# A change to a kernel

A Trainium2 kernel in raw Bass. Each change is traced through the code before it is run; then its result is given, and at the end why.

## The inputs

From the reference program:

~~~python
D_MODEL = 1024
BATCH = 1
SEQ = 256
DEPTH = 1
DEC_BATCH = 8
DEC_SEQ = 1
PAST_LEN = 2048
PAGE_SIZE = 128
N_META = 16
RET_HEADS = 4
RET_DK = 128
RET_DV = 256
RET_QK = RET_HEADS * RET_DK
RET_V = RET_HEADS * RET_DV
CHUNK = 128
LEAD_PAD = (-N_META) % CHUNK
ROPE_BASE = 10000.0
POOL_WINDOWS = (2, 4, 8, 16)
POOL_GROUPS = 4
POOL_GROUP_DIM = D_MODEL // 8
POOL_WIDTH = POOL_GROUPS * POOL_GROUP_DIM
POOL_BUF = max(POOL_WINDOWS) - 1
N_EXPERTS = 32
TOP_K = 4
D_FF = D_MODEL
SWIGLU_LIMIT = 7.0
SWIGLU_ALPHA = 1.702
MOE_BLOCK = 128
EPS = 1e-6
IN_WIDTHS = (RET_QK, RET_QK, RET_V, RET_V, POOL_WIDTH, D_MODEL, D_MODEL)
IN_TOTAL = sum(IN_WIDTHS)
IN_SPLITS = tuple(int(s) for s in np.cumsum(IN_WIDTHS)[:-1])
kernel_name = "gated_retention_pool_moe_step"
_drawn_inputs = setup_inputs
def setup_inputs(seed: int = 0) -> dict:
    key = jax.random.key(seed)
    ks = jax.random.split(key, 24)
    f32 = jnp.float32
    nrm = lambda k, shape, s: jax.random.normal(k, shape, f32) * s
    return {
        "x_prompt": nrm(ks[0], (BATCH, SEQ, D_MODEL), 1.0),
        "x_sample": nrm(ks[1], (DEC_BATCH, DEC_SEQ, D_MODEL), 1.0),
        "state_ret": nrm(ks[2], (DEPTH, DEC_BATCH, RET_HEADS, RET_DK, RET_DV), 0.5),
        "state_pool": nrm(ks[3], (DEPTH, DEC_BATCH, POOL_BUF, POOL_WIDTH), 1.0),
        "meta_tokens": nrm(ks[4], (N_META, D_MODEL), 1.0),
        "norm_mix": 1.0 + nrm(ks[5], (DEPTH, D_MODEL), 0.05),
        "w_in": nrm(ks[6], (DEPTH, D_MODEL, IN_TOTAL), D_MODEL ** -0.5),
        "ret_gn": 1.0 + nrm(ks[7], (DEPTH, RET_V), 0.05),
        "pool_w": nrm(ks[8], (DEPTH, POOL_GROUPS, POOL_GROUP_DIM, POOL_GROUP_DIM), POOL_GROUP_DIM ** -0.5),
        "pool_scale": 1.0 + nrm(ks[9], (DEPTH, POOL_WIDTH), 0.05),
        "w_ret_branch": nrm(ks[10], (DEPTH, RET_V, D_MODEL), RET_V ** -0.5),
        "w_pool_branch": nrm(ks[11], (DEPTH, POOL_WIDTH, D_MODEL), POOL_WIDTH ** -0.5),
        "w_out": nrm(ks[12], (DEPTH, D_MODEL, D_MODEL), D_MODEL ** -0.5),
        "norm_ffn": 1.0 + nrm(ks[13], (DEPTH, D_MODEL), 0.05),
        "w_router": nrm(ks[14], (DEPTH, D_MODEL, N_EXPERTS), D_MODEL ** -0.5),
        "b_router": nrm(ks[15], (DEPTH, N_EXPERTS), 0.01),
        "w_gate_up": nrm(ks[16], (DEPTH, N_EXPERTS, D_MODEL, 2 * D_FF), D_MODEL ** -0.5),
        "b_gate_up": nrm(ks[17], (DEPTH, N_EXPERTS, 2 * D_FF), 0.02),
        "w_down": nrm(ks[18], (DEPTH, N_EXPERTS, D_FF, D_MODEL), D_FF ** -0.5),
        "b_down": nrm(ks[19], (DEPTH, N_EXPERTS, D_MODEL), 0.02),
        "norm_final": 1.0 + nrm(ks[20], (D_MODEL,), 0.05),
    }
def setup_inputs(seed=0):
    import zlib
    import numpy as np
    out = dict(_drawn_inputs(seed))
    spreads = {}
    factors = {'b_gate_up': 5.648, 'b_down': 6.54}
    for name, (base, spread) in spreads.items():
        noise = np.random.default_rng([zlib.crc32(name.encode()), seed]).standard_normal(out[name].shape)
        drawn = base * np.exp(spread * noise) if base else spread * noise
        out[name] = __import__('jax').numpy.asarray(drawn.astype(out[name].dtype))
    for name, factor in factors.items():
        out[name] = (out[name] * factor).astype(out[name].dtype)
    return out
~~~

## The kernel

This version passes the check below. Parts that the changes do not touch are left out, as marked.

~~~python
from contextlib import ExitStack
import numpy as np
import concourse.bass as bass
from concourse import mybir
F32 = mybir.dt.float32
F32R = mybir.dt.float32r
I32 = mybir.dt.int32
U32 = mybir.dt.uint32
ALU = mybir.AluOpType
ACT = mybir.ActivationFunctionType
AX = mybir.AxisListType
P = 128
D = 1024
KD = D // P
NPR, NS, NM = 256, 8, 16
NT = NPR + NS
# ... lines 17 to 21 left out
NE = 32
TOPK = 4
CAP = 64
NPASS = -(-NT // CAP)
NPAIR = NE // 2
# ... lines 27 to 30 left out
UNIT = 2048
SLOT = 2 * UNIT
RING = 6
KC = KD // 2
# ... lines 35 to 44 stand in the diff
N_IN = len(PROJ)
T_POOL, T_YB, T_YA, T_OUT, T_END = 44, 48, 56, 64, 72
AUX_BANKS = {}
AUX_AFTER = {n: [] for n in range(-1, T_END)}
# ... lines 49 to 73 left out
    last = 0
# ... lines 75 to 132 left out
def build(nc, ins, outs):
# ... lines 134 to 136 left out
    with ExitStack() as ctx:
        def sem(name):
            return ctx.enter_context(nc.semaphore(name))
        mixer_only = ExitStack()
        def sb(name, n, dt=F32, where=ctx):
            return where.enter_context(nc.sbuf_tensor(name, [P, n], dt))
# ... lines 143 to 145 left out
        def slot(s):
            return ring[:, s * SLOT:(s + 1) * SLOT]
# ... lines 148 to 169 left out
        ident, ones = const("ident"), const("ones")
        z_T = sb("z_T", KD * NT).rearrange("p (k t) -> p k t", k=KD)
        y_T = z_T
# ... lines 173 to 188 left out
        ffn_pairs = small[:, 128:136]
# ... lines 190 to 230 left out
        x_T = sb("x_T", KD * P).rearrange("p (k j c) -> p k j c", k=KD, j=2)
        act_T = sb("act_T", 2 * KD * CAP).rearrange("p (j k c) -> p j k c", j=2, k=KD)
        h_raw = sb("h_raw", 2 * D).rearrange("p (j f) -> p j f", j=2)
        hg, hu, hs = (sb(n, KD * CAP).rearrange("p (m c) -> p m c", m=KD) for n in ("hg", "hu", "hs"))
        out_hi, out_lo = sb("out_hi", D, F32R), sb("out_lo", D, F32R)
        one_hot, pair_hot, gated = (sb(n, 3 * P).rearrange("p (t j c) -> p t j c", t=3, j=2)
                                    for n in ("one_hot", "pair_hot", "gated"))
        w_final = sb("w_final", D)
# ... lines 239 to 248 stand in the diff
        def y_tok(t):
            return banks((0, 2, 6)[t], 2)
        Y_HALVES = [(n, t) for n in range(2) for t in (2, 0, 1)]
        x_in = [sem(f"x_in{t}") for t in range(3)]
        ident_in, consts_in, rows_in, hist_in, misc_in, final_in = (
            sem(n) for n in ("ident_in", "consts_in", "rows_in", "hist_in", "misc_in", "final_in"))
        wmix_in = [sem(f"wmix_in{s}") for s in range(MIX_SLOTS)]
        state_in = [sem(f"state_in{s}") for s in range(4)]
        state_out = [sem(f"state_out{s}") for s in range(4)]
        expert_in = [sem(f"expert_in{s}") for s in range(RING)]
# ... lines 259 to 276 left out
        dve_step, act_step, pool_step = sem("dve_step"), sem("act_step"), sem("pool_step")
        used, half_done = sem("used"), sem("half_done")
        one_hot_ready, pair_hot_ready, gated_ready, gathered, x_ready = (
            sem(n) for n in ("one_hot_ready", "pair_hot_ready", "gated_ready", "gathered", "x_ready"))
        raw_ready, hidden_turned, hidden_took, silu_ready, act_ready = (
            sem(n) for n in ("raw_ready", "hidden_turned", "hidden_took", "silu_ready", "act_ready"))
        gate_biased, gate_clipped, up_clipped = sem("gate_biased"), sem("gate_clipped"), sem("up_clipped")
        down_half, out_ready, out_split, hot_ready = (sem(n) for n in ("down_half", "out_ready", "out_split", "hot_ready"))
# ... lines 285 to 291 stand in the diff
        class Steps:
            def __init__(self, eng, s):
                self.eng, self.s, self.n, self.base = eng, s, 0, 0
            def __call__(self, ins):
# ... lines 296 to 301 left out
            if n < T_YB:
                eng.wait_ge(act_took, n + 1)
            else:
                eng.wait_ge(dve_took, n - T_YB + 1)
# ... lines 306 to 337 stand in the diff
            w_in = ins["w_in"].rearrange("l (k p) n -> p (l k) n", p=P)
            w_pb = ins["w_pool_branch"].rearrange("l (k p) n -> p (l k) n", p=P)
            w_ret = ins["w_ret_branch"].rearrange("l (k p) n -> p (l k) n", p=P)
            w_out = ins["w_out"].rearrange("l (k p) n -> p (l k) n", p=P)
            for t in range(2):
                sp.dma_start(tok[:, t, :], x_prompt[0, t * P:(t + 1) * P, :]).then_inc(x_in[t], 16)
            sp.wait_ge(cleared, 2)
            sp.dma_start(tok[0:NS, 2, :], x_sample.rearrange("b s d -> (b s) d")).then_inc(x_in[2], 16)
            sp.dma_start(tok[NS:NS + NM, 2, :], meta).then_inc(x_in[2], 16)
            def mix_chunk(i):
# ... lines 348 to 352 left out
                if kind == "in":
                    cols = PROJ[c] * P
                    src = w_in[:, :, cols:cols + 2 * P]
                    dst = dst.rearrange("p (k n) -> p k n", k=KD)
                elif kind == "pb":
                    src = w_pb[:, :, c * 512:c * 512 + 512]
                    dst = dst.rearrange("p (k n) -> p k n", k=PG)
                else:
                    src = (w_ret if kind == "ret" else w_out)[:, :, c * 256:c * 256 + 256]
# ... lines 362 to 370 left out
            for s in range(4):
                sp.wait_ge(state_out[s], 32)
            sp.wait_ge(stored, 16 * 3)
            for s in range(2, 4):
                load_chunk(sp, HEAD, None, s)
            for i in range(C_PB, len(CHUNKS)):
                mix_chunk(i)
            for s in range(2):
                sp.wait_ge(tile_done, last_tile(len(CHUNKS) - MIX_SLOTS + 2 * s + 1) + 1)
# ... lines 380 to 400 stand in the diff
            sp.wait_ge(y_out, 16 * 3)
            sp.wait_ge(stored, 16 * 3)
            sp.wait_ge(ret_out, 16)
            for s in range(4):
                sp.wait_ge(state_out[s], 32)
        @block.gpsimd
        def _(pool):
# ... lines 408 to 438 left out
            for g, w in enumerate(WINDOWS):
                pool.wait_ge(act_took, P0 + g + 1)
                src, lag = p_ext[:, g], 1
                for i in range(g + 1):
# ... lines 443 to 446 left out
                    src, lag = dst, 2 * lag
# ... lines 448 to 487 left out
        def _(pe):
            mm = pe.matmul
            def aux(a):
# ... lines 491 to 493 left out
                kind, bank = a[0], AUX_BANKS[a][0]
                if kind == "v":
                    j = a[1]
                    pe.wait_ge(act_took, V0 + j + 1)
                    src = v_T[:, j % 2]
# ... lines 499 to 501 left out
                elif kind == "k":
                    j = a[1]
                    pe.wait_ge(roped, j + 1)
                    src = k_T[:, j]
# ... lines 506 to 571 left out
            def add_logits(d):
                pe.wait_ge(dve_took, T_OUT + d - T_YB + 1)
                for t in (0, 2, 1):
                    c0, n = TILES[t]
# ... lines 576 to 666 left out
            mm(psum[:, 2, 0:3 * NE], before, chosen.rearrange("p t e -> p (t e)"), start=True, stop=False)
            mm(psum[:, 2, NE:3 * NE].rearrange("p (t e) -> p t e", t=2), ones, chosen[:, 0:1].broadcast_to([P, 2, NE]),
               start=False, stop=False)
            mm(psum[:, 2, 2 * NE:3 * NE], ones, chosen[:, 1], start=False, stop=True).then_inc(placed, 1)
            keep_busy(3, 1)
            def count_tokens():
# ... lines 673 to 686 stand in the diff
                    x = x_T[:, 2 * k + i, 1 - j]
                    gate, up = (slot(s)[:, i * UNIT + a + n * 512:i * UNIT + a + (n + 1) * 512] for a in (0, D))
                    first, final = k == 0 and i == 0, k == KC - 1 and i == 1
                    mm(psum[0:CAP, 2 * j + n], x, gate, start=first, stop=final)
                    last = mm(psum[CAP:P, 2 * j + n], x, up, start=first, stop=final)
                    if final and n == 0:
# ... lines 693 to 711 stand in the diff
                    if m % 4 == 0:
                        pe.wait_ge(raw_ready, 2 * NE * r + 4 * p + 2 * j + 1 + m // 4)
                    f0 = m // 2 * 2 * P + m % 2
                    last = pe.transpose(psum[:, 6 + m // 4, (m % 4) * P:(m % 4 + 1) * P],
                                        h_raw[:, j, f0:f0 - m % 2 + 2 * P:2], ident)
                last.then_inc(hidden_turned, 1)
            def gather(r, g, half, bank):
                if half == 0:
                    pe.wait_ge(one_hot_ready, GATHERS * r + g + 1)
                for k in range(4 * half, 4 * half + 4):
                    d0 = k // 2 * 2 * P + k % 2
                    for t in range(3):
                        last = mm(psum[:, bank + half, (k % 4) * P:(k % 4 + 1) * P],
                                  normed[:, t, d0:d0 - k % 2 + 2 * P:2],
                                  one_hot[:, t].rearrange("p j c -> p (j c)"), start=t == 0, stop=t == 2)
                last.then_inc(gathered, 1)
# ... lines 728 to 732 left out
            def turn_gated(r, p, bank):
                pe.wait_ge(gated_ready, NPAIR * r + p + 1)
                for t in range(3):
                    last = pe.transpose(psum[:, bank, t * P:(t + 1) * P], gated[:, t].rearrange("p j c -> p (j c)"), ident)
                last.then_inc(gated_turned, 1)
            def scatter(r, s, tiles, bias=False):
                for d in tiles:
                    if d >= 2:
                        pe.wait_ge(y_added, ADDS * r + KD * s + d)
                    o, c = psum[:, 6 + d % 2, 0:NT], slice(d * P, (d + 1) * P)
                    if bias:
                        mm(o, b_dn[0:NE, c], g_b[0:NE, :], start=True, stop=True).then_inc(scattered, 1)
                    else:
                        mm(o, out_hi[:, c], hot_T[:, :], start=True, stop=False)
                        mm(o, out_lo[:, c], hot_T[:, :], start=False, stop=True).then_inc(scattered, 1)
            def turn_y(t):
# ... lines 749 to 759 stand in the diff
            def one_pass(r, known=None):
                if known is None:
                    pe.wait_ge(xn_ready, 3)
                gather(r, 0, 0, 4)
                gather(r, 0, 1, 4)
                if known is None:
# ... lines 766 to 772 stand in the diff
                turn_hidden(r, 0, 0)
                gather(r, 1, 0, 0)
                gather(r, 1, 1, 0)
                pe.wait_ge(g_b_ready, r + 1)
                for c in range(KC, 2 * KC):
                    if c == KC + 1:
# ... lines 779 to 828 stand in the diff
                with pe.Fori(0, NPASS - 1) as past:
                    r = past + 1
# ... lines 831 to 843 stand in the diff
            A = nc.scalar.activation
            act_e.dma_start(consts[:, 0:EARLY], ins["consts"][:, 0:EARLY]).then_inc(ident_in, 16)
            for o, name, n in ((0, "norm_mix", 8), (8, "ret_gn", 8), (16, "pool_scale", 4), (20, "norm_ffn", 8)):
                act_e.dma_start(rows[o:o + n, 0:P], ins[name].rearrange("l (a p) -> (l a) p", p=P)).then_inc(rows_in, 16)
            act_e.wait_ge(cleared, 1)
            step(A(small[:, 1:2], small[:, 0:1], ACT.Sqrt))
            for t in range(3):
                act_e.wait_ge(x_in[t], 32 if t == 2 else 16)
# ... lines 852 to 905 left out
            def exponents():
                act_e.wait_ge(neg_ready, 1)
                for t, (_, n) in enumerate(TILES):
                    A(expd[0:n, t], logits[0:n, t], ACT.Exp, bias=neg_top[0:n, t:t + 1]).then_inc(exp_ready, 1)
                A(sumsq[0:1, 0:1], sumsq[0:1, 0:1], ACT.Silu).then_inc(out_split, 1)
            def take_hidden(r, p, j, last):
                act_e.wait_ge(half_done, NE * r + 2 * p + j + 1)
                nc.scalar.copy(h_raw[:, j, 0:512], psum[:, 2 * j]).then_inc(raw_ready, 1)
                act_e.wait_ge(used, last + 1)
                nc.scalar.copy(h_raw[:, j, 512:D], psum[:, 2 * j + 1]).then_inc(raw_ready, 1)
# ... lines 916 to 930 stand in the diff
            def one_pass(r, known=None):
                if known is None:
# ... lines 933 to 958 stand in the diff
                c = slice(n * 512, (n + 1) * 512)
                act_e.wait_ge(y_full, i + 1)
                A(y_squares[t][0:rows_n, c], y_tok(t)[0:rows_n, c], ACT.Square,
                  accum_out=y_sums[0:rows_n, 3 * n + t:3 * n + t + 1]).then_inc(y_sq, 1)
            act_e.wait_ge(y_summed, 1)
            A(rms, y_sum, ACT.Sqrt, bias=const("eps")[:, 0:1], scale=1.0 / D).then_inc(y_rms, 1)
            act_e.wait_ge(y_rstd, 1)
            A(normed[0:NS, 2], normed[0:NS, 2], ACT.Copy, scale=rstd[0:NS, 2:3]).then_inc(y_s_ready, 1)
# ... lines 967 to 969 left out
        def _(dve):
            V = nc.vector
            step = Steps(dve, dve_step)
            def aux(a):
                i = AUX_AT[a]
                dve.wait_ge(aux_done, i + 1)
                kind, bank = a[0], AUX_BANKS[a][0]
# ... lines 977 to 1149 left out
            def choose_first():
                V.tensor_tensor(one_hot[:, :, 1], iota[:, :, 0], place[:, :, 1:2].broadcast_to([P, 3, CAP]),
                                ALU.is_equal).then_inc(one_hot_ready, 1)
            def take_x(r, g, bank):
                for half in range(2):
                    k = slice(4 * half, 4 * half + 4)
                    dve.wait_ge(gathered, 2 * GATHERS * r + 2 * g + 1 + half)
                    V.tensor_tensor(x_T[:, k].rearrange("p k j c -> p k (j c)"),
# ... lines 1158 to 1163 stand in the diff
                    dve.wait_ge(gathered, 2 * GATHERS * r + 1 + half)
                    V.tensor_tensor(x_T[:, k, 1], psum[:, 4 + half].rearrange("p (k j c) -> p k j c", k=4, j=2)[:, :, 1],
                                    ffn_pairs[:, k].rearrange("p (k c) -> p k c", c=1).broadcast_to([P, 4, CAP]),
                                    ALU.mult).then_inc(x_ready, 1)
            dve.wait_ge(zeroed, 7)
            choose_first()
            for t, (_, n) in enumerate(TILES):
                last = V.tensor_scalar(neg_top[0:n, t:t + 1], top[0:n, t, 0:1], -1.0, None, ALU.mult)
# ... lines 1172 to 1192 left out
            V.tensor_tensor(gates[:, :, :], gates[:, :, :],
                            gate_rec.rearrange("p (t a) -> p t a", a=1).broadcast_to([P, 3, NE]),
                            ALU.mult).then_inc(gates_ready, 1)
            dve.wait_ge(gates_ready, 1)
            V.tensor_scalar(gates_s[:, :, :], gates[:, :, :], 1.0 / ALPHA, None, ALU.mult).then_inc(y_added, 1)
            dve.wait_ge(y_added, 1)
            def bias(e, m0):
                return b_gu[:, bass.ds(e, 1), m0:m0 + KD].rearrange("p a (m c) -> p (a m) c", c=1).broadcast_to(
                    [P, KD, CAP])
# ... lines 1202 to 1216 stand in the diff
                V.tensor_tensor(gated, pair_hot, gates_s[:, :, bass.ds(2 * p, 2)].rearrange(
                    "p t (j c) -> p t j c", c=1).broadcast_to([P, 3, 2, CAP]), ALU.mult).then_inc(gated_ready, 1)
            def before_silu(r, p, j):
                e, n = 2 * p + j, NE * r + 2 * p + j
                turned = banks(6, 2).rearrange("p (m s c) -> p m s c", m=KD, s=2)
                dve.wait_ge(hidden_turned, n + 1)
                V.tensor_tensor(hg, turned[:, :, 0], bias(e, 0), ALU.add).then_inc(gate_biased, 1)
                V.tensor_tensor(hu, turned[:, :, 1], bias(e, KD), ALU.add).then_inc(hidden_took, 1)
                dve.wait_ge(gate_biased, n + 1)
# ... lines 1226 to 1236 stand in the diff
                    V.tensor_tensor(y_T[:, d], y_T[:, d], psum[:, 6 + d % 2, 0:NT], ALU.add).then_inc(y_added, 1)
            def load_passes():
                dve.wait_ge(passes_ready, 1)
                return dve.value_load(passes_i[0:1, 0:1], min_val=1, max_val=NPASS)
            def one_pass(r, known=None):
# ... lines 1242 to 1268 stand in the diff
                with dve.Fori(0, NPASS - 1) as past:
                    r = past + 1
                    with dve.If(passes > r):
                        V.tensor_scalar(place[:, :, :], place[:, :, :], float(CAP), None, ALU.subtract).then_inc(
                            place_ready, 1)
# ... lines 1274 to 1280 stand in the diff
            for i, (n, t) in enumerate(Y_HALVES):
                rows_n = TILES[t][1]
                c = slice(n * 512, (n + 1) * 512)
                dve.wait_ge(y_sq, i + 1)
                if i == 5:
                    V.tensor_tensor(y_sum, y_sums[:, 0:3], y_sums[:, 3:6], ALU.add).then_inc(y_summed, 1)
                V.tensor_tensor(normed[0:rows_n, t, c], y_tok(t)[0:rows_n, c], w_final[0:rows_n, c], ALU.mult).then_inc(
# ... lines 1288 to 1310 left out
~~~

## The check

Each version is built for the chip and then run in the instruction-level simulator with its race detector on. The run must end, and the outputs must be finite and agree with the reference within bounds. A version can fail by a data race, a semaphore race, a deadlock, NaN or inf, wrong values, a read of memory that it has not written, or a refusal by the build. The simulator fills memory that was never written with NaN and refuses most reads of bytes that still belong to an earlier tile.

## Change 1, to the kernel above

~~~diff
--- before.py
+++ after.py
@@ -35,10 +35,10 @@
 HEAD = [(0, "gu", k) for k in range(KC)] + [(1, "gu", k) for k in range(KC)]
 DOWN = [(0, "dn", q) for q in range(KC)]
 BODY = [(0, "gu", k) for k in range(KC)] + DOWN + [(1, "gu", k) for k in range(KC)]
-TAIL = DOWN
-PASS = len(HEAD) + (NPAIR - 1) * len(BODY) + len(TAIL)
+LAST = HEAD + DOWN + [(1, "dn", q) for q in range(KC)]
+PASS = len(HEAD) + (NPAIR - 2) * len(BODY) + len(LAST)
 assert PASS % RING == 0 and len(BODY) % RING == 0
-ADDS = KD * (NPAIR + 1)
+ADDS = KD * (NPAIR - 1)
 GATHERS = NPAIR + 1
 V0, K0, Q0, P0, G0, GA0, GB0 = 0, 8, 12, 16, 20, 28, 36
 PROJ = [*range(8, 16), *range(4, 8), *range(0, 4), *range(24, 28), *range(16, 24), *range(28, 36), *range(36, 44)]
@@ -239,10 +239,13 @@
         b_dn = sb("b_dn", D)
         g_T = sb("g_T", NT)
         g_b = sb("g_b", NT)
-        hot_T = sb("hot_T", NT, F32R)
-        slot_gate = sb("slot_gate", 4)[:, 0:1]
-        out_sq = sb("out_sq", D)
+        hot_T, hot_last = (sb(n, NT, F32R) for n in ("hot_T", "hot_last"))
+        slot_gates = sb("slot_gates", 4)
+        slot_gate, slot_gate_last = (slot_gates[:, i:i + 1] for i in range(2))
+        out_sq = sb("out_sq", D)[:, :]
         y_squares = (h_raw[:, 0], h_raw[:, 1], out_sq)
+        y_rows = y_squares
+        act_last = out_sq.rearrange("p (j k c) -> p j k c", j=2, k=KD)
         psum = ctx.enter_context(nc.psum_tensor("psum", [P, 8, 512], F32))
         def banks(a, n=1):
             return psum[:, a:a + n].rearrange("p b c -> p (b c)")
@@ -285,7 +288,8 @@
         gates_turned, g_T_ready, g_b_ready, scattered, y_added = (
             sem(n) for n in ("gates_turned", "g_T_ready", "g_b_ready", "scattered", "y_added"))
         gated_turned = sem("gated_turned")
-        bias_in = sem("bias_in")
+        bias_in, last_in = sem("bias_in"), sem("last_in")
+        y_whole, y_kept, y_returned, y_restored = (sem(n) for n in ("y_whole", "y_kept", "y_returned", "y_restored"))
         ffn_in, b_gu_in, gates_ready = (sem(n) for n in ("ffn_in", "b_gu_in", "gates_ready"))
         y_full, y_sq, y_summed, y_weighted, y_rms, y_rstd, y_ready, y_s_ready = (
             sem(n) for n in ("y_full", "y_sq", "y_summed", "y_weighted", "y_rms", "y_rstd", "y_ready", "y_s_ready"))
@@ -306,32 +310,40 @@
         TILES = ((0, P), (P, P), (2 * P, NS))
         gu_w = ins["w_gate_up"].rearrange("l e (k p i) f -> (l e) p k (i f)", p=P, i=2)
         dn_w = ins["w_down"].rearrange("l e (k p i) f -> (l e) p k (i f)", p=P, i=2)
-        def chunk_slot(p, c):
-            return (c if p is None else len(HEAD) + c) % RING
-        def chunk_number(r, p, c):
-            if p is None:
+        def chunk_slot(chunks, c):
+            return (c if chunks is HEAD else len(HEAD) + c) % RING
+        def chunk_number(r, chunks, p, c):
+            if chunks is HEAD:
                 return PASS * r + c
             return PASS * r + len(BODY) * (p - 1) + len(HEAD) + c
-        def counts(chunks, p, s):
-            return sum(32 if chunk[1] == "dn" else 16 for c, chunk in enumerate(chunks) if chunk_slot(p, c) == s)
-        def chunk_there(r, p, c):
-            s = chunk_slot(p, c)
-            head, body, tail = counts(HEAD, None, s), counts(BODY, 1, s), counts(TAIL, NPAIR, s)
-            whole = (head + body * (NPAIR - 1) + tail) * r
-            if p is None:
-                return whole + counts(HEAD[:c + 1], None, s)
-            return whole + head + body * (p - 1) + counts(BODY[:c + 1] if p is not NPAIR else TAIL[:c + 1], 1, s)
+        def counts(chunks, n, s):
+            return sum(32 if chunks[c][1] == "dn" else 16 for c in range(n) if chunk_slot(chunks, c) == s)
+        def chunk_there(r, chunks, p, c):
+            s = chunk_slot(chunks, c)
+            head, body, final = (counts(chunk, len(chunk), s) for chunk in (HEAD, BODY, LAST))
+            whole = (head + body * (NPAIR - 2) + final) * r
+            if chunks is HEAD:
+                return whole + counts(HEAD, c + 1, s)
+            return whole + head + body * (p - 1) + counts(chunks, c + 1, s)
         def load_chunk(sp, chunks, p, c):
             j, part, k = chunks[c]
-            s = chunk_slot(p, c)
-            e = 2 * (0 if p is None else p) + j
+            s = chunk_slot(chunks, c)
             if part == "gu":
+                e = 2 * (0 if chunks is HEAD else p) + j
                 src = gu_w[bass.ds(e, 1), :, k, :].rearrange("a p f -> p (a f)")
                 sp.dma_start(slot(s), src).then_inc(expert_in[s], 16)
+                return
+            e = 2 * (p - 1 + j)
+            if chunks is not LAST or c < len(LAST) - 1:
+                for i in range(2):
+                    src = dn_w[bass.ds(e + i, 1), :, k, :].rearrange("a p f -> p (a f)")
+                    sp.dma_start(slot(s)[:, i * UNIT:(i + 1) * UNIT], src).then_inc(expert_in[s], 16)
             else:
-                for i in range(2):
-                    src = dn_w[bass.ds(e - 2 + i, 1), :, k, :].rearrange("a p f -> p (a f)")
-                    sp.dma_start(slot(s)[:, i * UNIT:(i + 1) * UNIT], src).then_inc(expert_in[s], 16)
+                for f in range(2):
+                    for i in range(2):
+                        o = i * UNIT + f * D
+                        src = dn_w[bass.ds(e + i, 1), :, k, f * D:(f + 1) * D].rearrange("a p f -> p (a f)")
+                        sp.dma_start(slot(s)[:, o:o + D], src).then_inc(last_in if f else expert_in[s], 16)
         block = ctx.enter_context(nc.Block())
         @block.sync
         def _(sp):
@@ -380,21 +392,21 @@
                 load_chunk(sp, HEAD, None, 4 + s)
             def stream(r, chunks, p, first=0):
                 for c in range(first, len(chunks)):
-                    sp.wait_ge(used, chunk_number(r, p, c) - RING + 1)
+                    sp.wait_ge(used, chunk_number(r, chunks, p, c) - RING + 1)
                     load_chunk(sp, chunks, p, c)
             stream(0, HEAD, None, RING)
-            with sp.Fori(1, NPAIR) as p:
+            with sp.Fori(1, NPAIR - 1) as p:
                 stream(0, BODY, p)
             sp.wait_ge(passes_ready, 1)
             passes = sp.value_load(passes_i[0:1, 0:1], min_val=1, max_val=NPASS)
-            stream(0, TAIL, NPAIR)
+            stream(0, LAST, NPAIR - 1)
             with sp.If(passes > 1):
                 with sp.Fori(1, NPASS) as r:
                     with sp.If(passes > r):
                         stream(r, HEAD, None)
-                        with sp.Fori(1, NPAIR) as p:
+                        with sp.Fori(1, NPAIR - 1) as p:
                             stream(r, BODY, p)
-                        stream(r, TAIL, NPAIR)
+                        stream(r, LAST, NPAIR - 1)
             for t in range(2):
                 sp.wait_ge(y_ready, t + 1)
                 sp.dma_start(y_prompt[0, t * P:(t + 1) * P, :], normed[:, t, :]).then_inc(y_out, 16)
@@ -673,14 +685,14 @@
                 for t in range(3):
                     last = mm(psum[:, 3, 0:NE], ones, chosen[:, t], start=t == 0, stop=t == 2)
                 last.then_inc(totals_done, 1)
-            def use_gate_up(r, p, c, j, half):
-                k = BODY[c][2] if p is not None else HEAD[c][2]
-                e = 2 * (0 if p is None else p) + j
-                s = chunk_slot(p, c)
+            def use_gate_up(r, chunks, p, c, j, half):
+                k = chunks[c][2]
+                e = 2 * p + j
+                s = chunk_slot(chunks, c)
                 if half == 0:
                     if k % 2 == 0:
                         pe.wait_ge(x_ready, 2 * GATHERS * r + e + 1 + j + k // 2)
-                    pe.wait_ge(expert_in[s], chunk_there(r, p, c))
+                    pe.wait_ge(expert_in[s], chunk_there(r, chunks, p, c))
                 order = [(i, n) for n in range(2) for i in range(2)] if k == KC - 1 else [(i, n) for i in range(2)
                                                                                           for n in range(2)]
                 for i, n in order[2 * half:2 * half + 2]:
@@ -693,19 +705,41 @@
                         last.then_inc(half_done, 1)
                 if half == 1:
                     last.then_inc(used, 1)
-            def use_down(r, p, c):
-                q = BODY[c][2] if p is not NPAIR else TAIL[c][2]
-                s = chunk_slot(p, c)
-                pe.wait_ge(expert_in[s], chunk_there(r, p, c))
+            def down_rows(s, hidden, q, f, n):
+                for j in range(2):
+                    w = slot(s)[:, j * UNIT + f * D + n * 512:j * UNIT + f * D + (n + 1) * 512]
+                    last = mm(psum[j * CAP:(j + 1) * CAP, 4 + n], hidden[:, j, 2 * q + f], w, start=q == 0 and f == 0,
+                              stop=q == KC - 1 and f == 1)
+                if q == KC - 1 and f == 1 and n == 0:
+                    last.then_inc(down_half, 1)
+                return last
+            def use_down(r, chunks, p, c):
+                q = chunks[c][2]
+                s = chunk_slot(chunks, c)
+                pe.wait_ge(expert_in[s], chunk_there(r, chunks, p, c))
                 order = [(f, n) for n in range(2) for f in range(2)] if q == KC - 1 else [(f, n) for f in range(2)
                                                                                           for n in range(2)]
                 for f, n in order:
-                    for j in range(2):
-                        w = slot(s)[:, j * UNIT + f * D + n * 512:j * UNIT + f * D + (n + 1) * 512]
-                        last = mm(psum[j * CAP:(j + 1) * CAP, 4 + n], act_T[:, j, 2 * q + f], w,
-                                  start=q == 0 and f == 0, stop=q == KC - 1 and f == 1)
-                    if q == KC - 1 and f == 1 and n == 0:
-                        last.then_inc(down_half, 1)
+                    last = down_rows(s, act_T, q, f, n)
+                last.then_inc(used, 1)
+            def use_last_down(r, c):
+                p = NPAIR - 1
+                q = LAST[c][2]
+                s = chunk_slot(LAST, c)
+                if q == 0:
+                    pe.wait_ge(expert_in[s], chunk_there(r, LAST, p, c))
+                    for n in range(2):
+                        pe.wait_ge(out_split, 2 * NPAIR * r + 2 * p + n)
+                        for f in range(2):
+                            last = down_rows(s, act_last, q, f, n)
+                else:
+                    for f in range(2):
+                        if f == 0:
+                            pe.wait_ge(expert_in[s], chunk_there(r, LAST, p, c))
+                        elif q == KC - 1:
+                            pe.wait_ge(last_in, 32 * r + 32)
+                        for n in range(2):
+                            last = down_rows(s, act_last, q, f, n)
                 last.then_inc(used, 1)
             def turn_hidden(r, p, j):
                 for m in range(KD):
@@ -749,11 +783,19 @@
                 c0, n = TILES[t]
                 for d in range(KD):
                     mm(y_tok(t)[0:n, d * P:(d + 1) * P], y_T[:, d, c0:c0 + n], ident, start=d % 4 == 0, stop=False)
-            def top_up(n, t):
+            def top_up(n, t, hot, final):
                 c0, rows_n = TILES[t]
                 o, c = y_tok(t)[0:rows_n, n * 512:(n + 1) * 512], slice(n * 512, (n + 1) * 512)
-                mm(o, hot_T[:, c0:c0 + rows_n], out_hi[:, c], start=False, stop=False)
-                return mm(o, hot_T[:, c0:c0 + rows_n], out_lo[:, c], start=False, stop=True)
+                mm(o, hot[:, c0:c0 + rows_n], out_hi[:, c], start=False, stop=False)
+                return mm(o, hot[:, c0:c0 + rows_n], out_lo[:, c], start=False, stop=final)
+            def y_back(past):
+                pe.wait_ge(y_kept, 3 * past + 3)
+                for d in range(KD):
+                    if d >= 2:
+                        pe.wait_ge(y_restored, KD * past + d - 1)
+                    for t, (c0, n) in enumerate(TILES):
+                        last = pe.transpose(psum[:, 4 + d % 2, c0:c0 + n], y_rows[t][0:n, d * P:(d + 1) * P], ident[0:n, 0:n])
+                    last.then_inc(y_returned, 1)
             def load_passes():
                 pe.wait_ge(passes_ready, 1)
                 return pe.value_load(passes_i[0:1, 0:1], min_val=1, max_val=NPASS)
@@ -766,7 +808,7 @@
                     count_tokens()
                 for c in range(KC):
                     for half in range(2):
-                        use_gate_up(r, None, c, 0, half)
+                        use_gate_up(r, HEAD, 0, c, 0, half)
                     if c == 2:
                         turn_gates(r)
                 pe.wait_ge(y_added, ADDS * r + 1)
@@ -779,50 +821,77 @@
                         pe.wait_ge(bias_in, 16)
                         pe.wait_ge(hidden_took, NE * r + 1)
                     for half in range(2):
-                        use_gate_up(r, None, c, 1, half)
+                        use_gate_up(r, HEAD, 0, c, 1, half)
                         if KC + 1 <= c < KC + 3:
                             d = 4 * (c - KC - 1) + 2 * half
                             scatter(r, 0, (d, d + 1), bias=True)
-                with pe.Fori(1, NPAIR) as p:
+                with pe.Fori(1, NPAIR - 1) as p:
                     for c in range(KC):
                         for half in range(2):
-                            use_gate_up(r, p, c, 0, half)
+                            use_gate_up(r, BODY, p, c, 0, half)
                             if c == 2:
                                 gather(r, p + 1, half, 2)
                         if c == 0:
                             pe.wait_ge(y_added, ADDS * r + KD * p + 1)
                             turn_hidden(r, p - 1, 1)
                     pe.wait_ge(act_ready, NE * r + 2 * p)
-                    use_down(r, p, KC)
+                    use_down(r, BODY, p, KC)
                     turn_hidden(r, p, 0)
-                    use_down(r, p, KC + 1)
-                    use_down(r, p, KC + 2)
+                    use_down(r, BODY, p, KC + 1)
+                    use_down(r, BODY, p, KC + 2)
                     turn_gated(r, p - 1, 0)
-                    use_down(r, p, KC + 3)
+                    use_down(r, BODY, p, KC + 3)
                     pe.wait_ge(hot_ready, NPAIR * r + p)
                     for c in range(2 * KC, 3 * KC):
                         if c == 2 * KC + 1:
                             pe.wait_ge(out_split, 2 * NPAIR * r + 2 * p + 1)
                             pe.wait_ge(hidden_took, NE * r + 2 * p + 1)
                         for half in range(2):
-                            use_gate_up(r, p, c, 1, half)
+                            use_gate_up(r, BODY, p, c, 1, half)
                             if 2 * KC + 1 <= c < 2 * KC + 3:
                                 d = 4 * (c - 2 * KC - 1) + 2 * half
                                 scatter(r, p, (d, d + 1))
                 passes = load_passes() if known is None else known
-                pe.wait_ge(y_added, ADDS * r + KD * NPAIR + 1)
-                turn_hidden(r, NPAIR - 1, 1)
-                turn_y(0)
+                p = NPAIR - 1
+                for c in range(KC):
+                    for half in range(2):
+                        use_gate_up(r, LAST, p, c, 0, half)
+                        if c == 2:
+                            gather(r, p + 1, half, 2)
+                    if c == 0:
+                        pe.wait_ge(y_added, ADDS * r + KD * p + 1)
+                        turn_hidden(r, p - 1, 1)
+                pe.wait_ge(x_ready, 2 * GATHERS * r + 2 * GATHERS)
+                for c in range(KC, 2 * KC):
+                    for half in range(2):
+                        use_gate_up(r, LAST, p, c, 1, half)
+                    if c == KC:
+                        pe.wait_ge(hidden_took, NE * r + 2 * p)
+                        turn_hidden(r, p, 0)
+                        turn_gated(r, p - 1, 4)
+                    if c == KC + 2:
+                        turn_gated(r, p, 5)
+                        turn_y(0)
+                pe.wait_ge(act_ready, NE * r + 2 * p)
+                pe.wait_ge(g_T_ready, NPAIR * r + NPAIR)
+                use_down(r, LAST, p, 2 * KC)
+                pe.wait_ge(hidden_took, NE * r + 2 * p + 1)
+                turn_hidden(r, p, 1)
+                use_down(r, LAST, p, 2 * KC + 1)
+                turn_y(1)
+                use_down(r, LAST, p, 2 * KC + 2)
+                use_down(r, LAST, p, 2 * KC + 3)
                 pe.wait_ge(hidden_took, NE * r + NE)
                 turn_y(2)
                 pe.wait_ge(act_ready, NE * r + NE)
-                use_down(r, NPAIR, 0)
-                turn_gated(r, NPAIR - 1, 2)
-                use_down(r, NPAIR, 1)
+                use_last_down(r, 3 * KC)
+                use_last_down(r, 3 * KC + 1)
+                pe.wait_ge(hot_ready, NPAIR * r + NPAIR - 1)
+                for n, t in Y_HALVES:
+                    top_up(n, t, hot_T, False)
+                use_last_down(r, 3 * KC + 2)
                 pe.wait_ge(hot_ready, NPAIR * r + NPAIR)
-                turn_y(1)
-                use_down(r, NPAIR, 2)
-                use_down(r, NPAIR, 3)
+                use_last_down(r, 3 * KC + 3)
                 return passes
             passes = one_pass(0)
             with pe.If(passes > 1):
@@ -831,13 +900,15 @@
                     with pe.If(passes > r):
                         pe.wait_ge(out_split, 2 * NPAIR * r + 1)
                         for n, t in Y_HALVES:
-                            top_up(n, t)
-                        scatter(past, NPAIR, range(KD))
+                            last = top_up(n, t, hot_last, True)
+                        last.then_inc(y_whole, 1)
+                        y_back(past)
+                        pe.wait_ge(y_restored, KD * r)
                         one_pass(r, passes)
             for n, t in Y_HALVES:
                 if t == 2:
                     pe.wait_ge(out_split, 2 * NPAIR * passes + n)
-                top_up(n, t).then_inc(y_full, 1)
+                top_up(n, t, hot_last, True).then_inc(y_full, 1)
         @block.scalar
         def _(act_e):
             step = Steps(act_e, act_step)
@@ -916,15 +987,15 @@
             def silu(r, p, j):
                 act_e.wait_ge(gate_clipped, NE * r + 2 * p + j + 1)
                 A(hs[:, :, :], hg[:, :, :], ACT.Silu, scale=ALPHA).then_inc(silu_ready, 1)
-            def take_gates(r, p, bank):
+            def take_gates(r, p, bank, gate):
                 act_e.wait_ge(gated_turned, NPAIR * r + p + 1)
-                A(g_T[:, :], psum[:, bank, 0:NT], ACT.Copy, accum_out=slot_gate).then_inc(g_T_ready, 1)
-            def take_down(r, p, last):
+                A(g_T[:, :], psum[:, bank, 0:NT], ACT.Copy, accum_out=gate).then_inc(g_T_ready, 1)
+            def take_down(r, p, last, gate):
                 act_e.wait_ge(down_half, NPAIR * r + p + 1)
                 act_e.wait_ge(g_T_ready, NPAIR * r + p + 1)
-                A(out_hi[:, 0:512], psum[:, 4], ACT.Copy, scale=slot_gate).then_inc(out_ready, 1)
+                A(out_hi[:, 0:512], psum[:, 4], ACT.Copy, scale=gate).then_inc(out_ready, 1)
                 act_e.wait_ge(used, last + 1)
-                A(out_hi[:, 512:D], psum[:, 5], ACT.Copy, scale=slot_gate).then_inc(out_ready, 1)
+                A(out_hi[:, 512:D], psum[:, 5], ACT.Copy, scale=gate).then_inc(out_ready, 1)
             def load_passes():
                 act_e.wait_ge(passes_ready, 1)
                 return act_e.value_load(passes_i[0:1, 0:1], min_val=1, max_val=NPASS)
@@ -933,26 +1004,38 @@
                     exponents()
                 act_e.wait_ge(gates_turned, r + 1)
                 nc.scalar.copy(g_b[0:NE, :], psum[0:NE, 3, 0:NT]).then_inc(g_b_ready, 1)
-                take_hidden(r, 0, 0, chunk_number(r, None, KC - 1))
+                take_hidden(r, 0, 0, chunk_number(r, HEAD, 0, KC - 1))
                 silu(r, 0, 0)
-                take_hidden(r, 0, 1, chunk_number(r, None, 2 * KC - 1))
+                take_hidden(r, 0, 1, chunk_number(r, HEAD, 0, 2 * KC - 1))
                 silu(r, 0, 1)
-                with act_e.Fori(1, NPAIR) as p:
-                    take_hidden(r, p, 0, chunk_number(r, p, KC - 1))
+                with act_e.Fori(1, NPAIR - 1) as p:
+                    take_hidden(r, p, 0, chunk_number(r, BODY, p, KC - 1))
                     silu(r, p, 0)
-                    take_gates(r, p - 1, 0)
-                    take_down(r, p - 1, chunk_number(r, p, 2 * KC - 1))
-                    take_hidden(r, p, 1, chunk_number(r, p, 3 * KC - 1))
+                    take_gates(r, p - 1, 0, slot_gate)
+                    take_down(r, p - 1, chunk_number(r, BODY, p, 2 * KC - 1), slot_gate)
+                    take_hidden(r, p, 1, chunk_number(r, BODY, p, 3 * KC - 1))
                     silu(r, p, 1)
+                p = NPAIR - 1
+                take_hidden(r, p, 0, chunk_number(r, LAST, p, KC - 1))
+                take_gates(r, p - 1, 4, slot_gate)
+                silu(r, p, 0)
+                act_e.wait_ge(hot_ready, NPAIR * r + p)
+                take_gates(r, p, 5, slot_gate_last)
+                take_hidden(r, p, 1, chunk_number(r, LAST, p, 2 * KC - 1))
+                silu(r, p, 1)
                 passes = load_passes() if known is None else known
                 A(small[:, 1:2], small[:, 0:1], ACT.Sqrt)
-                take_gates(r, NPAIR - 1, 2)
-                take_down(r, NPAIR - 1, chunk_number(r, NPAIR, KC - 1))
+                take_down(r, p - 1, chunk_number(r, LAST, p, 3 * KC - 1), slot_gate)
+                take_down(r, p, chunk_number(r, LAST, p, 4 * KC - 1), slot_gate_last)
                 return passes
             passes = one_pass(0)
             with act_e.If(passes > 1):
-                with act_e.Fori(1, NPASS) as r:
+                with act_e.Fori(0, NPASS - 1) as past:
+                    r = past + 1
                     with act_e.If(passes > r):
+                        act_e.wait_ge(y_whole, r)
+                        for t, (_, n) in enumerate(TILES):
+                            nc.scalar.copy(y_rows[t][0:n], y_tok(t)[0:n]).then_inc(y_kept, 1)
                         one_pass(r, passes)
             for i, (n, t) in enumerate(Y_HALVES):
                 rows_n = TILES[t][1]
@@ -1158,6 +1241,13 @@
                                     psum[:, bank + half].rearrange("p (k c) -> p k c", k=4),
                                     ffn_pairs[:, k].rearrange("p (k c) -> p k c", c=1).broadcast_to([P, 4, P]),
                                     ALU.mult).then_inc(x_ready, 1)
+            def take_last_x(r):
+                for half in range(2):
+                    k = slice(4 * half, 4 * half + 4)
+                    dve.wait_ge(gathered, 2 * GATHERS * r + 2 * NPAIR + 1 + half)
+                    V.tensor_tensor(x_T[:, k, 0], psum[:, 2 + half].rearrange("p (k j c) -> p k j c", k=4, j=2)[:, :, 0],
+                                    ffn_pairs[:, k].rearrange("p (k c) -> p k c", c=1).broadcast_to([P, 4, CAP]),
+                                    ALU.mult).then_inc(x_ready, 1)
             def take_first_x(r):
                 for half in range(2):
                     k = slice(4 * half, 4 * half + 4)
@@ -1202,15 +1292,15 @@
             def choose(r, g):
                 dve.wait_ge(gathered, 2 * GATHERS * r + 2 * g)
                 same_place(one_hot, 2 * g).then_inc(one_hot_ready, 1)
-            def take_down(r, p):
+            def take_down(r, p, gate):
                 for n in range(2):
                     c = slice(n * 512, (n + 1) * 512)
                     dve.wait_ge(out_ready, 2 * NPAIR * r + 2 * p + 1 + n)
-                    V.scalar_tensor_tensor(out_lo[:, c], psum[:, 4 + n], slot_gate, out_hi[:, c].bitcast(F32), ALU.mult,
+                    V.scalar_tensor_tensor(out_lo[:, c], psum[:, 4 + n], gate, out_hi[:, c].bitcast(F32), ALU.mult,
                                            ALU.subtract).then_inc(out_split, 1)
-            def take_hot(r, p):
+            def take_hot(r, p, hot):
                 dve.wait_ge(g_T_ready, NPAIR * r + p + 1)
-                V.tensor_scalar(hot_T[:, :], g_T[:, :], 0.0, None, ALU.is_gt).then_inc(hot_ready, 1)
+                V.tensor_scalar(hot[:, :], g_T[:, :], 0.0, None, ALU.is_gt).then_inc(hot_ready, 1)
             def gate_pair(r, p):
                 same_place(pair_hot, 2 * p + 1).then_inc(pair_hot_ready, 1)
                 dve.wait_ge(pair_hot_ready, NPAIR * r + p + 1)
@@ -1226,11 +1316,11 @@
                 V.tensor_scalar(hg, hg, LIMIT, None, ALU.min).then_inc(gate_clipped, 1)
                 dve.wait_ge(hidden_took, n + 1)
                 V.tensor_scalar(hu, hu, LIMIT, -LIMIT, ALU.min, ALU.max).then_inc(up_clipped, 1)
-            def after_silu(r, p, j):
+            def after_silu(r, p, j, hidden):
                 n = NE * r + 2 * p + j
                 dve.wait_ge(up_clipped, n + 1)
                 dve.wait_ge(silu_ready, n + 1)
-                V.scalar_tensor_tensor(act_T[:, j], hu, 1.0, hs, ALU.add, ALU.mult).then_inc(act_ready, 1)
+                V.scalar_tensor_tensor(hidden[:, j], hu, 1.0, hs, ALU.add, ALU.mult).then_inc(act_ready, 1)
             def add_scattered(r, n):
                 for d in range(KD):
                     dve.wait_ge(scattered, ADDS * r + KD * n + d + 1)
@@ -1242,27 +1332,38 @@
                 choose(r, 1)
                 before_silu(r, 0, 0)
                 take_x(r, 1, 0)
-                after_silu(r, 0, 0)
+                after_silu(r, 0, 0, act_T)
                 add_scattered(r, 0)
                 dve.wait_ge(gates_turned, r + 1)
                 V.memset(gates[:, :, :], 0.0).then_inc(gates_ready, 1)
                 before_silu(r, 0, 1)
-                after_silu(r, 0, 1)
-                with dve.Fori(1, NPAIR) as p:
+                after_silu(r, 0, 1, act_T)
+                with dve.Fori(1, NPAIR - 1) as p:
                     choose(r, p + 1)
                     gate_pair(r, p - 1)
                     before_silu(r, p, 0)
                     take_x(r, p + 1, 2)
-                    dve.wait_ge(used, chunk_number(r, p, 2 * KC - 1) + 1)
-                    after_silu(r, p, 0)
-                    take_hot(r, p - 1)
-                    take_down(r, p - 1)
+                    dve.wait_ge(used, chunk_number(r, BODY, p, 2 * KC - 1) + 1)
+                    after_silu(r, p, 0, act_T)
+                    take_hot(r, p - 1, hot_T)
+                    take_down(r, p - 1, slot_gate)
                     add_scattered(r, p)
                     before_silu(r, p, 1)
-                    after_silu(r, p, 1)
-                gate_pair(r, NPAIR - 1)
-                take_hot(r, NPAIR - 1)
-                take_down(r, NPAIR - 1)
+                    after_silu(r, p, 1, act_T)
+                p = NPAIR - 1
+                choose(r, p + 1)
+                gate_pair(r, p - 1)
+                take_last_x(r)
+                before_silu(r, p, 0)
+                after_silu(r, p, 0, act_last)
+                take_hot(r, p - 1, hot_T)
+                dve.wait_ge(gated_turned, NPAIR * r + p)
+                gate_pair(r, p)
+                take_hot(r, p, hot_last)
+                before_silu(r, p, 1)
+                after_silu(r, p, 1, act_last)
+                take_down(r, p - 1, slot_gate)
+                take_down(r, p, slot_gate_last)
                 return load_passes() if known is None else known
             passes = one_pass(0)
             with dve.If(passes > 1):
@@ -1274,7 +1375,9 @@
                         dve.wait_ge(place_ready, r)
                         dve.wait_ge(gathered, 2 * GATHERS * r)
                         choose_first()
-                        add_scattered(past, NPAIR)
+                        for d in range(KD):
+                            dve.wait_ge(y_returned, KD * past + d + 1)
+                            V.tensor_copy(y_T[:, d], psum[:, 4 + d % 2, 0:NT]).then_inc(y_restored, 1)
                         take_first_x(r)
                         one_pass(r, passes)
             dve.wait_ge(final_in, 16)
~~~

### Trace

1. The diff, in its order.
- Schedule: `LAST` has 16 chunks and replaces `TAIL`; `PASS` and `ADDS` change.
- SBUF: adds `hot_last` and a second gate column; `act_last` and `y_rows` are views of `out_sq`/`h_raw`.
- Semaphores: `last_in, y_whole, y_kept, y_returned, y_restored`.
- Chunk helpers are keyed by list; the last chunk's load is split over `expert_in[s]` and `last_in`.
- SP: the body loop ends at p=14, then `LAST`.
- PE: `down_rows`, `use_last_down`, `top_up(hot, final)`, `y_back` and a peeled pair 15; gate transposes go to banks 4 and 5.
- ACT: gate argument, peeled pair, copies into `y_rows`.
- DVE: `take_last_x`, gate/hot/hidden arguments, peeled pair, `y_T` restore.

2. Ring numbers. `PASS` = 8+14·12+16 = 192, divisible by 6. `chunk_number(0, LAST, 15, c)` = 12·14+8+c = 176+c; 176 mod 6 = 2 and `chunk_slot` gives (8+c)%6, also 2 at c=0. PE consumes LAST c=0..15 in ascending order, each ending in `used`, so SP's `used >= 176+c-5` frees the right slot. In the next pass HEAD c=5 (slot 5) waits for `used` 192, the end of the split chunk.

3. Down weights. `e = 2 * (p - 1 + j)`: BODY p=14 gives experts 26 and 27; LAST gives 28 and 29 for j=0, 30 and 31 for j=1. Does the split chunk break the counts? f=0 adds 2·16 to `expert_in[5]`, and `counts` books 32. f=1 adds 32 to `last_in`, awaited as `32 * r + 32` before f=1 is read. Offsets `i * UNIT + f * D` match `down_rows`. The DMA page's warning about sharing a semaphore concerns partial counts; here each wait demands the full sum of both DMAs, and nothing else is in flight on that semaphore.

4. Gather 16. `x_ready` is 34 per pass. Expert 30 waits for 31 and 32 (gather 15). Expert 31 waits for 33 and 34, which `take_last_x` makes. It runs before `before_silu`, so could it overwrite x that c=3 still reads? It writes only `x_T[:, k, 0]`, while c=0..3 read index `1 - j` = 1. Index 0's reader was expert 29, earlier on PE than the gather. Gather 16 fills banks 2 and 3 after `turn_hidden(14,1)` waited for both raw copies; expert 31 rewrites them only after `x_ready` 34.

5. Banks 6 and 7. `add_scattered` runs for n=0..14, 120 adds plus the base increment from `gates_s`: 121. PE waits `KD*15+1` = 121. `turn_hidden(15,0)` waits `hidden_took` 30, the read by `before_silu(14,1)`. `turn_hidden(15,1)` waits 31, `turn_y(2)` waits 32. Each is the prior DVE read.

6. Gates in banks 4 and 5. Their last readers are the take_downs of pair 13, which bring `out_split` to 1+28 = 29; BODY p=14 waited for 29. `turn_gated(14,4)` needs `gated_ready` 15, from `gate_pair(14)`, issued before `take_last_x`. Is there a cycle with ACT? ACT: take_hidden(15,0), take_gates(14), silu(15,0), hot_ready 15, take_gates(15). DVE: before_silu(15,0), after_silu, take_hot(14), gate_pair(15). PE: turn_hidden(15,0), turn_gated(14), chunks 5 and 6, turn_gated(15). Every arrow points forwards. `g_T` is overwritten after `hot_ready` 15, `gated` after `gated_turned` 15. PE waits `g_T_ready` 16 before down matmuls touch banks 4 and 5.

7. Banks 0 to 3. `turn_y(0)` writes 0 and 1 after `turn_hidden(15,0)` saw both raw copies. `turn_y(1)` writes 2 and 3 after the same for j=1. Starts fall at d=0 and d=4, one per bank; the PSUM page says a starting matmul clears bits over the whole bank on the quadrants written, so the later d overwrite and both top_ups add. No other matmul enters those banks afterwards in the pass.

8. `act_last`. The removed DVE wait on `used` protected `act_T`. Does the peeled pair need it? It writes `act_last` instead, so pair 14's downs keep `act_T` intact. PE reads `act_last` after `act_ready` 32; both j are complete. The size 2·8·64 = 1024 fits `out_sq`. Its other writers, ACT's Square and the copies, wait on `y_full`/`y_whole`, issued by PE after its reads, and the page on TensorE says matmuls complete in program order.

9. Handover of pairs 14 and 15. take_down(14) raises `out_split` to 30 and 31; `use_last_down` q=0 waits `30+n` before restarting bank 4+n. Chunk 13 follows, then `hot_ready` 15 and the top_up of pair 14 with `hot_T`. ACT rewrites `out_hi` only after `down_half` 16, which chunk 15 raises at (f=1,n=0), after those top_ups; bank 4 is complete there, while bank 5 waits for `used` 192. The final loop waits 32 and 33, then uses `hot_last`. take_down(15) scales by `slot_gate_last`, written by take_gates(15).

10. Deadlock at take_down(14): ACT first needs silu(15,1), hence before_silu(15,1), hence `turn_hidden(15,1)`, which PE issues after chunk 8, needing only `act_ready` 30 and `g_T_ready` 16. take_hidden(15,1) needs `used` for LAST chunk 7, already past. It closes forwards.

11. Further passes, past=0. PE waits `out_split` 33, tops up and signals `y_whole` 1. ACT copies three tiles (`y_kept` 3). PE transposes through banks 4 and 5, waiting `y_restored` d-1; d=2 needs 1, the copy out of bank 4. DVE copies at `y_returned` d+1. PE waits 8 before `gather(r,0,…,4)` reuses those banks. `y_T`'s old readers precede `y_returned`. `h_raw` is rewritten only after a later `half_done`. Rows [n,128] with `ident[0:n,0:n]` give [128,n]: legal shapes. `scattered` and `y_added` both advance 120 per pass, matching `ADDS`.

12. Operands and space. `y_rows[t][0:n]` is written before it is read; `hot_last` is written whole, in the F32R dtype `hot_T` had. `hot_last` takes 264·4 = 1056 bytes; the total cannot be formed because many allocations are left out.

13. Weighing. No fault followed from any printed line. The riskiest new access is pair 15's down restarting banks 4 and 5 while pair 14's output is still being split; `pe.wait_ge(out_split, 2 * NPAIR * r + 2 * p + n)` closes it. What remains open is SBUF room and the left-out lines. The forecast is a pass.

Verdict before the run: it passes the check (chance of passing: 85 in 100).

### Result

The version passed the check. It also gave the right result on a Trainium2 chip.

## Why change 1 passed

A near version failed with a semaphore race:

~~~text
SemaphoreRace: PE (I-2428) waits for semaphore $126 expert_in5 >= 544, which can be met by SP (I-319) (incremented it to 528), SP (I-320) (incremented it to 544) and also by SP (I-321) (incremented it to 560), SP (I-322) (incremented it to 576): on hardware the wait may pass after either.
~~~

From that version to this one:

~~~diff
--- before.py
+++ after.py
@@ -289,5 +289,5 @@
             sem(n) for n in ("gates_turned", "g_T_ready", "g_b_ready", "scattered", "y_added"))
         gated_turned = sem("gated_turned")
-        bias_in = sem("bias_in")
+        bias_in, last_in = sem("bias_in"), sem("last_in")
         y_whole, y_kept, y_returned, y_restored = (sem(n) for n in ("y_whole", "y_kept", "y_returned", "y_restored"))
         ffn_in, b_gu_in, gates_ready = (sem(n) for n in ("ffn_in", "b_gu_in", "gates_ready"))
@@ -317,10 +317,6 @@
                 return PASS * r + c
             return PASS * r + len(BODY) * (p - 1) + len(HEAD) + c
-        def signals(chunks, c):
-            if chunks is LAST and c == len(LAST) - 1:
-                return 64
-            return 32 if chunks[c][1] == "dn" else 16
         def counts(chunks, n, s):
-            return sum(signals(chunks, c) for c in range(n) if chunk_slot(chunks, c) == s)
+            return sum(32 if chunks[c][1] == "dn" else 16 for c in range(n) if chunk_slot(chunks, c) == s)
         def chunk_there(r, chunks, p, c):
             s = chunk_slot(chunks, c)
@@ -339,5 +335,5 @@
                 return
             e = 2 * (p - 1 + j)
-            if signals(chunks, c) == 32:
+            if chunks is not LAST or c < len(LAST) - 1:
                 for i in range(2):
                     src = dn_w[bass.ds(e + i, 1), :, k, :].rearrange("a p f -> p (a f)")
@@ -348,5 +344,5 @@
                         o = i * UNIT + f * D
                         src = dn_w[bass.ds(e + i, 1), :, k, f * D:(f + 1) * D].rearrange("a p f -> p (a f)")
-                        sp.dma_start(slot(s)[:, o:o + D], src).then_inc(expert_in[s], 16)
+                        sp.dma_start(slot(s)[:, o:o + D], src).then_inc(last_in if f else expert_in[s], 16)
         block = ctx.enter_context(nc.Block())
         @block.sync
@@ -739,8 +735,8 @@
                 else:
                     for f in range(2):
-                        if q < KC - 1:
+                        if f == 0:
                             pe.wait_ge(expert_in[s], chunk_there(r, LAST, p, c))
-                        else:
-                            pe.wait_ge(expert_in[s], chunk_there(r, LAST, p, c) - 32 * (1 - f))
+                        elif q == KC - 1:
+                            pe.wait_ge(last_in, 32 * r + 32)
                         for n in range(2):
                             last = down_rows(s, act_last, q, f, n)
~~~

The easiest place to break is the last down chunk, LAST index 15, which PE starts when only half is loaded. Its four DMAs are in flight together in slot 5.

Recounting `expert_in5` in the first pass: HEAD gives 16, fourteen body trips give 32 each (448, so 464 with HEAD), and LAST index 3 gives 16 and index 9 gives 32, which makes 512. The near version put all four DMAs on that semaphore, raising it to 528, 544, 560 and 576. PE waited for `chunk_there(r, LAST, p, c) - 32 * (1 - f)`, that is 544. The message names exactly this: I-319 and I-320 can meet I-2428's wait, but so can I-321 and I-322.

The deciding rule comes from the DMA skill page, and the message agrees. A DMA's increment of 16 arrives in parts as its engines finish, and nothing orders DMAs across engines, so parts of the second half can fill the count while first-half bytes are missing.

Here `.then_inc(last_in if f else expert_in[s], 16)` ends `expert_in5` at 544, and `pe.wait_ge(last_in, 32 * r + 32)` guards the second half. Each wait now needs every increment in flight on its semaphore. Slot 5 is loaded again only after `used` reaches 192.

The trace in hindsight. The forecast was right. Step 3 decided it: it saw both 32-counts, cited the shared-semaphore warning and found that "nothing else is in flight on that semaphore", which is what the near version lacked. Step 13 named a different access as riskiest, the restart of banks 4 and 5.

Step 10 is false in "needing only act_ready 30 and g_T_ready 16": `turn_hidden(15,1)` also stands behind chunk 8's `expert_in` wait, `hidden_took` 31 and its own `raw_ready` waits. All come from earlier work, so its conclusion stands.

The other recounted numbers hold, among them 176+c, 34, 121, 29, 192 and 1056. Step 12's space doubt rested on left-out allocations; the pass settles that this version fits.

To carry over. When a load is split so that its first part can be used early, check whether the later part's DMAs, in flight at once, increment the semaphore of the early wait. An early wait is sound only if every increment of that semaphore that it does not count is ordered after the wait or after the increments that it counts.
